# A change to a kernel

A Trainium2 kernel in raw Bass. Each change is traced through the code before it is run; then its result is given, and at the end why.

## The inputs

From the reference program:

~~~python
D_MODEL = 1024
BATCH = 1
SEQ = 512
DEPTH = 1
RET_HEADS = 4
RET_QK_DIM = 128
RET_V_DIM = 256
RET_CHUNK = 128
RET_QK_WIDTH = RET_HEADS * RET_QK_DIM
RET_V_WIDTH = RET_HEADS * RET_V_DIM
ROPE_BASE = 10000.0
SGU_GROUPS = 4
SGU_GROUP_DIM = 256
SGU_CHUNK = 128
SGU_WIDTH = SGU_GROUPS * SGU_GROUP_DIM
IN_WIDTHS = (RET_QK_WIDTH, RET_QK_WIDTH, RET_V_WIDTH, RET_V_WIDTH, SGU_WIDTH, SGU_WIDTH, D_MODEL, D_MODEL)
IN_WIDTH = 7168
IN_SPLITS = (512, 1024, 2048, 3072, 4096, 5120, 6144)
PEER_HEADS = 8
PEER_N_KEYS = 128
PEER_N_EXPERTS = PEER_N_KEYS * PEER_N_KEYS
PEER_KEY_DIM = 256
PEER_HALF = PEER_KEY_DIM // 2
PEER_TOPK = 16
PEER_TOKEN_BLOCK = 128
N_MOD = 6
EPS = 1e-6
_first_inputs = first_inputs
_narrow_inputs = first_inputs
CHUNK = 64
GDN_HEADS = 4
GDN_DK = 128
GDN_DV = 128
CONV_W = 4
GLA_HEADS = 4
GLA_DK = 64
GLA_DV = 128
GLA_RANK = 16
GLA_NORMALIZER = 16.0
HGRN_HEADS = 4
HGRN_EXPAND = 128
HGRN_DV = 128
LB_FLOOR = 1e-30
N_EXPERTS = 16
N_GROUPS = 4
def setup_inputs(seed=0):
    out = dict(first_inputs(seed))
    for name, value in second_inputs(seed + 1).items():
        if name != "x":
            out[name + "_2"] = value
    for name, value in third_inputs(seed + 2).items():
        if name != "x":
            out[name + "_3"] = value
    return out
def setup_inputs(seed=0):
    import zlib
    import numpy as np
    out = dict(_drawn_inputs(seed))
    spreads = {}
    factors = {}
    for name, (base, spread) in spreads.items():
        noise = np.random.default_rng([zlib.crc32(name.encode()), seed]).standard_normal(out[name].shape)
        drawn = base * np.exp(spread * noise) if base else spread * noise
        out[name] = __import__('jax').numpy.asarray(drawn.astype(out[name].dtype))
    for name, factor in factors.items():
        out[name] = (out[name] * factor).astype(out[name].dtype)
    return out
~~~

## The kernel

This version passes the check below. Parts that the changes do not touch are left out, as marked.

~~~python
from collections import namedtuple
from contextlib import ExitStack, contextmanager
from itertools import count
import numpy as np
import concourse.bass as bass
from concourse import mybir
F32 = mybir.dt.float32
U32 = mybir.dt.uint32
F32R = mybir.dt.float32r
ACT = mybir.ActivationFunctionType
ALU = mybir.AluOpType
AX = mybir.AxisListType
P = 128
SEQ = 512
NT = SEQ // P
D = 1024
KD = D // P
BANK = 512
# ... lines 19 to 28 left out
def stage(nc, name, *signals):
    sems = [nc.alloc_semaphore(f"{name}_{s}") for s in signals]
# ... lines 31 to 39 left out
def buffers(nc, **shapes):
    with ExitStack() as ctx:
        made = []
        for name, shape in shapes.items():
            shape, dtype = (shape, F32) if isinstance(shape, list) else shape
            made.append(place(nc, ctx, f"{name}_{next(NUMBERS)}", shape, dtype))
        yield made
# ... lines 47 to 50 left out
def over(nc, under, name, shape, dtype=F32):
# ... lines 52 to 54 left out
    half = cut.shape[1] // 2
# ... lines 56 to 58 left out
        c, half = divmod(core.loaded, 2)
# ... lines 60 to 69 left out
    first = core.taken
# ... lines 71 to 74 left out
    start, core.splits = core.splits, min(end, 2 * len(core.plan))
# ... lines 76 to 80 left out
def split_piece(nc, core, dve, c, half, cols=PIECE):
# ... lines 82 to 84 left out
        cols = core.plan[c][1][half].shape[1] * core.plan[c][1][half].shape[2]
# ... lines 86 to 93 left out
    cols = core.plan[c][1][half].shape[1] * core.plan[c][1][half].shape[2]
# ... lines 95 to 101 left out
    cols = core.plan[c][1][half].shape[1] * core.plan[c][1][half].shape[2]
# ... lines 103 to 125 left out
    for _ in range(number):
        next(steps, None)
def project(nc, core, name, xT, runs, kt=KD, loads=(), beside=None, aside=None, after=None, deferred=False):
# ... lines 129 to 284 left out
    def __init__(self, signals, tables, pe=None, act=None, dve=None, pool=None, loads=()):
        self.signals, self.tables, self.loads = signals, tables, loads
# ... lines 287 to 289 left out
        self.steps, self.done = part(eng, *sems) if part is not None else iter(()), 0
    def until(self, number):
        advance(self.steps, number - self.done)
        self.done = max(self.done, number)
    def rest(self):
        for _ in self.steps:
# ... lines 296 to 299 left out
    mine = lambda t: (2 * t, 2 * t + 1)
# ... lines 301 to 308 left out
    def copy(act, t, turned, copied):
        for n in mine(t):
            act.wait_ge(turned, n + 1)
            nc.scalar.copy(yT[0][transposed_bank(KD, n)], view(n)).then_inc(copied, 1)
# ... lines 313 to 319 left out
def project_along(nc, core, name, xT, runs, banks, side, kt=KD):
# ... lines 321 to 414 left out
        done = nc.vector.scalar_tensor_tensor(out[:, back:], u[:, 0:SEQ - back], tap(width - 1 - back), out[:, back:], ALU.mult, ALU.add)
# ... lines 416 to 425 left out
    for half in range(groups):
# ... lines 427 to 432 left out
    t, half = divmod(n, nf // 4)
# ... lines 434 to 436 left out
def copy_transposed(nc, core, act, nf, dst, transposed, copied=None):
    for n in range(NT * nf // 4):
        act.wait_ge(transposed, n + 1)
        done = nc.scalar.copy(dst[transposed_bank(nf, n)], transposed_view(core, n))
# ... lines 441 to 444 left out
        at = transposed_bank(nf, n)
        dve.wait_ge(copied, n + 1)
        nc.vector.tensor_tensor(parts[1][at], transposed_view(core, n), parts[0][at].bitcast(F32), ALU.subtract)
def transpose(nc, core, name, src, dst, nf=KD):
# ... lines 449 to 459 left out
def row_stats(nc, core, dve, src, mv, width, groups, first=0):
# ... lines 461 to 474 left out
def inverse_root(nc, core, pool, v, eps, ready, done, number=0):
# ... lines 476 to 479 left out
def norm(nc, core, name, src, dst, dstT, eps, rms, gain, shift, rows=()):
# ... lines 481 to 538 left out
def closing(nc, core, name, src, yT, how, x, h, eps, rms, gain, shift, loads=(), rows=()):
    first = take(core, name, 2)
# ... lines 541 to 718 left out
    rows = mod[:, 0:2, :].rearrange("p a f -> p (a f)")
# ... lines 720 to 817 left out
    signals = ("ada_used", "ada_landed0", "ada_landed1")
    def pool_part(pool, used, *landed):
        for n, (part, k) in enumerate(lines):
            if n >= 2:
                pool.wait_ge(used, n - 1)
            pool.dma_start(ring[:, n % 2, :], ada_lines(d, part, k)).then_inc(landed[n % 2], 16)
    def dve_part(dve, used, *landed):
        for n, (part, k) in enumerate(lines):
            dve.wait_ge(landed[n % 2], 16 * (n // 2 + 1))
            rows = mod[:, 2 * part:2 * part + 2, :].rearrange("p a f -> p (a f)")
            add_lines(nc, dve, rows, ring[:, n % 2, :], c_col[:, k:k + 1]).then_inc(used, 1)
            yield
# ... lines 830 to 834 left out
    H = RET_HEADS
    ra, rb, weights = core.row_b[:, 0:512], core.row_b[:, 512:1024], core.tmp
    decay = rot[:, :, 0:SEQ]
    rows = mod[:, 2:6, :].rearrange("p a f -> p (a f)")
    turned_bank = lambda n: core.ps[:, 4 + n % 2, :]
    loads = [(cosine[:], d["const_cos"]), (sine[:], d["const_sin"])]
    scores = lambda s: (core.ps[:, 0, :], core.ps[:, 1, 0:3 * P], core.ps[:, 2, 0:2 * P], core.ps[:, 1, 3 * P:4 * P])[s]
    turns = ((0, 1), (2, 2), (1, NT), (3, NT))
    out = lambda t: core.ps[:, 4 + t // 2, t % 2 * RET_DV:(t % 2 + 1) * RET_DV]
    signals = ("rotated", "transposed", "moved", "spread", "cleared", "decay_loaded", "scored", "weighted", "summed", "copied")
# ... lines 845 to 900 left out
    def pool_part(pool, loaded, rotated, transposed, moved, spread, cleared, decay_loaded, scored, weighted, summed, copied):
        pool.wait_ge(transposed, 2 * NT)
        pool.dma_start(decay, d["const_ret_decay"]).then_inc(decay_loaded, 16)
        yield
# ... lines 905 to 968 left out
    turn, copy, rest = turning(nc, core, y, yT, (4, 6))
    loads = [(core.row_a[:], d["ret_gn_g"][0, :].partition_broadcast(P)), (core.row_b[:], d["norm2_g"][0, :].partition_broadcast(P))]
    part = lambda g: y[:, g // RET_HEADS, (g % RET_HEADS) * RET_DV:(g % RET_HEADS + 1) * RET_DV]
    def pe_part(pe, loaded, gained, var_ready, root_ready, normed, turned, copied, cleared):
        for t in range(NT):
            pe.wait_ge(normed, t + 1)
            turn(pe, t, turned, cleared)
            yield
    def act_part(act, loaded, gained, var_ready, root_ready, normed, turned, copied, cleared):
        for t in range(NT):
            copy(act, t, turned, copied)
            yield
    def pool_part(pool, loaded, gained, var_ready, root_ready, normed, turned, copied, cleared):
        pool.wait_ge(loaded, 16 * len(loads))
        for t in range(2):
            nc.gpsimd.tensor_tensor(gate[:, t, :], gate[:, t, :], core.row_a[:], ALU.mult).then_inc(gained, 1)
        inverse_root(nc, core, pool, mv[:, :, 1:2], 1e-6, var_ready, root_ready)
        for t in range(2, NT):
            nc.gpsimd.tensor_tensor(gate[:, t, :], gate[:, t, :], core.row_a[:], ALU.mult).then_inc(gained, 1)
        yield
# ... lines 989 to 1013 left out
    turn, copy, rest = turning(nc, core, u, yT, (6, 4))
    loads = [(core.row_a[:], d["sgu_ln_g"][0, :].partition_broadcast(P)), (core.row_b[:], d["sgu_ln_b"][0, :].partition_broadcast(P)),
             (mixer_b[:], d["sgu_b_t"])]
    def pe_part(pe, loaded, masked, mixer_loaded, var_ready, root_ready, normed, mixed, gated, turned, copied, cleared):
        pe.wait_ge(masked, 1)
        for t in range(NT):
            pe.wait_ge(normed, t + 1)
            if t >= 2:
                pe.wait_ge(gated, t - 1)
            for g in range(SGU_GROUPS):
                mm = nc.tensor.matmul(mixed_at(t, g), mixer[:, g, :], gates[:, t, g * SGU_DIM:(g + 1) * SGU_DIM], start=True, stop=True)
            mm.then_inc(mixed, 1)
            yield
        for t in range(NT):
            pe.wait_ge(gated, NT)
            turn(pe, t, turned, cleared)
            yield
    def act_part(act, loaded, masked, mixer_loaded, var_ready, root_ready, normed, mixed, gated, turned, copied, cleared):
        for t in range(NT):
            copy(act, t, turned, copied)
            yield
    def pool_part(pool, loaded, masked, mixer_loaded, var_ready, root_ready, normed, mixed, gated, turned, copied, cleared):
        pool.dma_start(mixer[:], d["sgu_w_t"]).then_inc(mixer_loaded, 16)
        pool.wait_ge(mixer_loaded, 16)
        nc.gpsimd.affine_select(out=mixer[:], in_=mixer[:], compare_op=ALU.is_ge, fill=0.0, base=0,
                                pattern=[[0, SGU_GROUPS], [1, P]], channel_multiplier=-1).then_inc(masked, 1)
        inverse_root(nc, core, pool, mv[:, :, 1:2], 1e-6, var_ready, root_ready)
        yield
# ... lines 1042 to 1071 left out
    with buffers(nc, a=[P, NT, D], b=[P, NT, D], c=[P, NT, D]) as (a, b, c):
# ... lines 1073 to 1077 left out
        with buffers(nc, cosine=[P, NT, 64], sine=[P, NT, 64]) as (cosine, sine):
# ... lines 1079 to 1085 left out
        with buffers(nc, mixer=[P, SGU_GROUPS, P], mixer_b=[P, SGU_GROUPS]) as (mixer, mixer_b):
# ... lines 1087 to 1180 left out
    H, K, Q = UNIT_HEADS, TOPK, UNIT_PICKS
    rows = d["peer_uv"]
    gate2, product_tmp = mod[:, 5, :], mod[:, 4, :]
    first = take(core, "peer_q", UNITS)
# ... lines 1185 to 1192 left out
    with buffers(nc, qT=[P, PAIRS, SEQ], keysT=[P, PAIRS, PEER_KEYS], scores_even=[P, PAIRS, PEER_KEYS],
                 expert=([P, NT, PICKS], U32), sub_s=[P, UNIT_PAIRS, K], sub_i=([P, UNIT_PAIRS, K], U32), sub_f=[P, UNIT_PAIRS, K],
                 top_i=([P, H, K], U32), digit=([P, Q], U32), digit_f=[P, Q], key_f=[P, 2, Q], steps=[P, K],
                 total=[P, H], gates=[P, 2, PEER_HEADS, K], score=[P, PICKS], weight=[P, PICKS]) as (
            qT, keysT, scores_even, expert, sub_s, sub_i, sub_f, top_i, digit, digit_f, key_f, steps, total, gates, score, weight):
# ... lines 1198 to 1478 left out
                def early(batch):
                    for n in range(*EARLY_BATCHES[batch]):
                        dot(n)
# ... lines 1482 to 1578 left out
    with buffers(nc, mod=[P, 6, D], c_col=[P, KD]) as (mod, c_col):
# ... lines 1580 to 1600 left out
def strip(buf, s, lo=0, hi=None):
# ... lines 1602 to 1648 left out
def gated_heads(nc, core, y, gate, gain, width, before=None):
    f = y.shape[2]
    heads = f // width
    n = NT * heads
    mv = core.mv[:, 0:n, :]
    def pool_part(pool, var_ready, root_ready):
        inverse_root(nc, core, pool, mv[:, :, 1:2], 1e-6, var_ready, root_ready)
# ... lines 1656 to 1684 left out
GDN_HEADS, GDN_DK = 4, 128
LEVELS = 7
SMALL, SMALL_LEVELS = 32, 5
# ... lines 1688 to 1691 left out
def delta_scan(nc, core, d, qkvT, beta_row, g_row, g_tmp, dt_bias, a_rate, cols, masks, small_mask, u, vb, o, keys, attn, edge, diag, rhs):
    H, N = GDN_HEADS, 2 * GDN_HEADS
# ... lines 1694 to 1701 left out
    corners = [slice(SMALL * i, SMALL * (i + 1)) for i in range(P // SMALL)]
# ... lines 1703 to 1706 left out
    signals = ("picks", "squared", "unit_summed", "inverted", "rooted", "units_kept", "units_spread0", "units_spread1", "unit_scaled", "shifted", "logged", "rated", "scanned",
               "turned", "valued", "rows_kept", "spread0", "spread1", "edged", "decayed", "scored", "applied", "copied_blocks", "masked", "first", "scaled", "second", "updated",
               "widened", "gathered", "sided", "solved", "stored", "output", "copied")
# ... lines 1710 to 1738 left out
        for half in range(2):
# ... lines 1740 to 1859 left out
        for half in range(2):
# ... lines 1861 to 1874 left out
    def dve_part(dve, *sems):
# ... lines 1876 to 1935 left out
        for half in range(2):
# ... lines 1937 to 1968 left out
            for level in range(LEVELS):
# ... lines 1970 to 1977 left out
                for g in range(2):
# ... lines 1979 to 1982 left out
                    if level < SMALL_LEVELS:
# ... lines 1984 to 1986 left out
                        if level == SMALL_LEVELS - 1 and g == 1:
# ... lines 1988 to 1990 left out
                            done.then_inc(on.widened, 1)
# ... lines 1992 to 2012 left out
def keep_tokens(nc, core, d):
    def pool_part(pool, kept, zeroed):
        pool.dma_start(core.kept_h, core.h[:]).then_inc(kept, 16)
        nc.gpsimd.memset(core.one_row[:], 1.0)
        nc.gpsimd.memset(core.causal[:], 0.0)
        nc.gpsimd.memset(core.tile_row[:], 1.0).then_inc(zeroed, 1)
        pool.wait_ge(zeroed, 1)
        nc.gpsimd.affine_select(out=core.causal[:], in_=core.causal[:], compare_op=ALU.is_ge, fill=-1e30,
                                base=0, pattern=[[1, P]], channel_multiplier=-1)
        nc.gpsimd.memset(core.tile_row[:].rearrange("p (t n) -> p t n", t=NT)[:, :, 0], 0.0)
        pool.wait_ge(kept, 16)
    def dve_part(dve, kept, zeroed):
        yield
    return ("kept", "zeroed"), pool_part, dve_part, None, None
STASHED = ("ag", "bqk", "bv", "cf", "cq", "ci", "bg", "cg")
# ... lines 2028 to 2034 stand in the diff
            project(nc, core, "delta_in", core.hT, [
                ("aqkv", 3, "feature", ("conv", taps, None, 4, feature_tiles(qkvT))),
# ... lines 2037 to 2039 left out
        with buffers(nc, keys=[P, 2, PACKED], attn=[P, 2, PACKED], edge=[P, NT, P], diag=[P, 8, P], rhs=[P, 2, P]) as (
                keys, attn, edge, diag, rhs):
            stash = lambda name: (name, 1, "token" if name in ("ag", "bv", "ci") else "feature", ("stash", [core.stash[name]]))
            project_along(nc, core, "delta", core.hT, [stash("ag"), ("ma", 2, "token", ("act", ACT.Copy, columns(core.h))), stash("bqk"), stash("bv"),
                                                       stash("cf"), stash("cq"), stash("ci")], (6, 7),
                          delta_scan(nc, core, d, qkvT, beta_row, g_row, g_tmp, dt_bias, a_rate, cols, masks, small_mask, u, vb, o, keys, attn, edge, diag, rhs))
LAST = LEVELS
AHEAD = 3
DROPS = 4
# ... lines 2049 to 2055 stand in the diff
    pairs_of = lambda a, level: a.rearrange("p (b i) -> p b i", i=2 << level)
    older = lambda a, level: pairs_of(a, level)[:, :, 0:1 << level]
    newer = lambda a, level: pairs_of(a, level)[:, :, 1 << level:2 << level]
    close_set = lambda a, level: a.rearrange("p (b i) -> p b i", i=1 << level)
    far_pairs = [(s, t) for t in range(NT) for s in range(t)]
    FAR = len(far_pairs)
    steps = [(u, level) for u in range(len(units)) for level in (LAST, *range(LEVELS))]
    step_of = [step for step, (_, level) in enumerate(steps) if level != LAST]
# ... lines 2064 to 2072 stand in the diff
        far_spot = 4 if H == 1 else 3
        far_turns = [(n, part) for n in range(H) for part in range(2)]
        far_bank = lambda part: 5 + part if H == 1 else 5
        far_part = lambda part: slice(4 * part, min(4 * part + 4, FAR))
        def difference(eng, turn):
            u, level = steps[step_of[turn]]
            cum = units[u][3]
            last_old = pairs_of(cum, level)[:, :, (1 << level) - 1:1 << level]
            if level == 0:
# ... lines 2082 to 2089 stand in the diff
            pool.wait_ge(differed, 2)
            for turn in range(2, TURNS):
                u, level = steps[step_of[turn]]
                if turn >= DROPS:
                    pool.wait_ge(keyed, turn - DROPS + 1)
                if sums is not None and u:
                    pool.wait_ge(summed, u)
                difference(nc.gpsimd, turn).then_inc(differed, 1)
# ... lines 2098 to 2104 stand in the diff
                if level == LAST:
                    return
                turn = turn_of[step]
                heads, q, k, cum, last = units[u]
                if turn >= AHEAD:
                    dve.wait_ge(scored, step_of[turn - AHEAD] + 1)
                if 1 <= turn <= AHEAD:
                    dve.wait_ge(zeroed_keys, turn)
                dve.wait_ge(raised, turn + 1)
                if level:
                    nc.vector.tensor_tensor(older(keys[:, turn % AHEAD, :], level), older(drop[:, turn % DROPS, :], level), older(k, level), ALU.mult)
                nc.vector.tensor_tensor(close_set(queries[:, turn % AHEAD, :], level), newer(drop[:, turn % DROPS, :], level),
                                        newer(q, level), ALU.mult).then_inc(keyed, 1)
            def place_step(step):
# ... lines 2119 to 2140 stand in the diff
                for n, (s, t) in enumerate(far_pairs):
                    if t - s == 1:
                        done = nc.vector.tensor_copy(bias[:, n:n + 1], last[:, s:t])
                    else:
                        done = nc.vector.tensor_reduce(bias[:, n:n + 1], last[:, s:t], AX.X, ALU.add)
                dve.drain().then_inc(referred, 1)
            def far_keys(u):
                heads, q, k, cum, last = units[u]
                dve.wait_ge(raised_far, u + 1)
# ... lines 2150 to 2152 left out
                done.then_inc(far_ready, 1)
            difference(nc.vector, 0).then_inc(differed, 1)
            difference(nc.vector, 1).then_inc(differed, 1)
# ... lines 2156 to 2159 left out
            for step, (u, level) in enumerate(steps):
                spot = step % STEPS
# ... lines 2162 to 2167 left out
                if sums is not None and spot == 2 and u + 1 < len(units):
                    sums(dve, u + 1)
# ... lines 2170 to 2176 stand in the diff
                if level == LAST:
                    return
                turn = turn_of[step]
                act.wait_ge(differed, turn + 1)
# ... lines 2181 to 2183 left out
                done.then_inc(raised, 1)
            def raise_far(u):
                heads, q, k, cum, last = units[u]
                if u:
                    act.wait_ge(far_scored, 2 * H * u)
                act.wait_ge(referred, u + 1)
# ... lines 2190 to 2192 left out
                done.then_inc(raised_far, 1)
            def copy_far(u, n, part):
                act.wait_ge(far_scored, 2 * (H * u + n) + part + 1)
                if u:
                    act.wait_ge(output, u)
# ... lines 2198 to 2203 stand in the diff
                    done = nc.scalar.copy(o[:, :, col:col + P], core.ps[:, out_bank(u, n), :].rearrange("p (t f) -> p t f", t=NT))
                done.then_inc(stored, 1)
# ... lines 2206 to 2208 left out
            for step, (u, level) in enumerate(steps):
                spot = step % STEPS
                if step + 3 < len(steps):
                    raise_drop(step + 3)
                if spot == 0:
                    raise_far(u)
                if spot == 2 and u:
# ... lines 2216 to 2225 stand in the diff
                heads, q, k, cum, last = units[u]
                if step >= 2:
# ... lines 2228 to 2247 stand in the diff
                    for t in range(NT):
                        at = slice(t * P, (t + 1) * P)
                        nc.tensor.matmul(core.ps[:, out_bank(u, n), at], scores[:, u % 2, n, at], v[:, t, col:col + P], start=t == 0, stop=False)
            def score_far(u, n, part):
                r, rows, _ = units[u][0][n]
                number = 2 * (H * u + n) + part
                pe.wait_ge(far_ready, u + 1)
# ... lines 2255 to 2260 left out
            def apply_far(u):
# ... lines 2262 to 2266 left out
                mm.then_inc(output, 1)
            score(0)
            for step, (u, level) in enumerate(steps):
                spot = step % STEPS
# ... lines 2271 to 2282 left out
def gla_decay(nc, core, lr, qkT, w2, b2, logs, last):
    cum = core.tmp
    def pe_part(pe, spare, gated, shifted, logged):
        for u in range(2):
            nc.tensor.matmul(spare(u), w2[:, u * P:(u + 1) * P], lr[:], start=True, stop=True).then_inc(gated, 1)
    def act_part(act, gated, shifted, logged):
        for u in range(2):
            act.wait_ge(shifted, u + 1)
            nc.scalar.activation(cum[:, u, :], logs[:, u, :], ACT.Abs)
        act.drain()
        nc.scalar.activation(cum[:, 0:2, :], cum[:, 0:2, :], ACT.Exp, scale=-1.0)
        act.drain()
        nc.scalar.activation(cum[:, 0:2, :], cum[:, 0:2, :], ACT.Ln, bias=1.0).then_inc(logged, 1)
        yield
    def dve_part(spare):
        def part(dve, gated, shifted, logged):
            for u in range(2):
                dve.wait_ge(gated, u + 1)
                nc.vector.tensor_scalar(logs[:, u, :], spare(u), b2[:, u:u + 1], -1.0, ALU.add, ALU.mult).then_inc(shifted, 1)
# ... lines 2302 to 2312 left out
            for u in range(2):
                nc.vector.tensor_copy(last[:, u, :], cum[:, u, :].rearrange("p (t n) -> p t n", t=NT)[:, :, P - 1])
# ... lines 2315 to 2324 stand in the diff
    def act_part(act, differed, raised, bounded, logged, keyed):
        act.wait_ge(differed, 1)
        nc.scalar.activation(lb[:, EXP, :], lb[:, EXP, :], ACT.Exp).then_inc(raised, 1)
        yield
        act.wait_ge(bounded, 1)
        nc.scalar.activation(lb[:, LOG_LB, :], lb[:, TMP, :], ACT.Ln).then_inc(logged, 1)
        nc.scalar.activation(lb[:, LOG_REST, :], lb[:, REST, :], ACT.Ln).then_inc(logged, 1)
        yield
    def act_keys(act, come, differed, raised, bounded, logged, keyed):
        act.wait_ge(come, 16 * number)
        nc.scalar.activation(k[:], logs[:], ACT.Sigmoid, scale=-1.0).then_inc(keyed, 1)
        yield
        nc.scalar.activation(q[:], q[:], ACT.Silu).then_inc(keyed, 1)
        yield
    def dve_part(dve, differed, raised, bounded, logged, keyed):
        nc.vector.tensor_tensor(lb[:, EXP, :], lb[:, TMP, :], lb[:, TMP, :], ALU.subtract).then_inc(differed, 1)
        yield
        dve.wait_ge(raised, 1)
# ... lines 2343 to 2367 left out
def hgrn_decay(nc, core, logs, lb, last, tmp):
    H = 4
    def act_part(act, shifted, logged):
        nc.scalar.activation(tmp[:], logs[:], ACT.Abs)
        act.drain()
        nc.scalar.activation(tmp[:], tmp[:], ACT.Exp, scale=-1.0)
        act.drain()
        nc.scalar.activation(tmp[:], tmp[:], ACT.Ln, bias=1.0).then_inc(logged, 1)
        yield
        for h in range(H):
            act.wait_ge(shifted, h + 1)
            nc.scalar.activation(tmp[:, h, :], logs[:, h, :], ACT.Abs, bias=lb[:, MINUS_LOG_LB, h:h + 1])
        act.drain()
        nc.scalar.activation(tmp[:], tmp[:], ACT.Exp, scale=-1.0)
        act.drain()
        nc.scalar.activation(tmp[:], tmp[:], ACT.Ln, bias=1.0).then_inc(logged, 1)
        yield
    def dve_part(dve, shifted, logged):
# ... lines 2386 to 2389 left out
        for h in range(H):
            nc.vector.tensor_scalar(logs[:, h, :], logs[:, h, :], lb[:, LOG_REST, h:h + 1], None, ALU.add).then_inc(shifted, 1)
# ... lines 2392 to 2404 left out
def hgrn_sums(nc, dve, core, logs, last, h):
    dve.drain()
    nc.vector.tensor_tensor_scan(logs[:, h, :], core.tile_row[:], logs[:, h, :], 0.0, ALU.mult, ALU.add)
# ... lines 2408 to 2416 stand in the diff
def branch_features(nc, core, o, gate, gain, share, oT, squash_share, tables, loads, ahead, bound=None):
    heads = GDN_HEADS
    mv = core.mv[:, 0:NT * heads, :]
    bank = lambda t: core.ps[:, 4 + t, :]
    view = lambda t: bank(t).rearrange("p (f t) -> p f t", f=4)
    signals = ("squashed", "var_ready", "root_ready", "normed", "turned", "copied", "come")
# ... lines 2423 to 2425 left out
    def pe_part(pe, loaded, squashed, var_ready, root_ready, normed, turned, copied, come, *more):
        for t in range(NT):
            pe.wait_ge(normed, t + 1)
            for f in range(4):
                mm = nc.tensor.transpose(bank(t)[:, f * P:(f + 1) * P], o[:, t, f * P:(f + 1) * P], core.ident[:])
            mm.then_inc(turned, 1)
            yield
    def act_part(act, loaded, squashed, var_ready, root_ready, normed, turned, copied, come, *more):
# ... lines 2434 to 2442 left out
        for t in range(NT):
            act.wait_ge(turned, t + 1)
            nc.scalar.copy(oT[0][:, :, t * P:(t + 1) * P], view(t)).then_inc(copied, 1)
# ... lines 2446 to 2452 left out
    def pool_part(pool, loaded, squashed, var_ready, root_ready, normed, turned, copied, come, *more):
        inverse_root(nc, core, pool, mv[:, :, 1:2], 1e-6, var_ready, root_ready)
        for dst, src in ahead:
            pool.dma_start(dst, src).then_inc(come, 16)
        if ahead:
            pool.wait_ge(come, 16 * len(ahead))
        yield
    def dve_part(dve, loaded, squashed, var_ready, root_ready, normed, turned, copied, come, *more):
# ... lines 2461 to 2486 left out
def second_mixer(nc, core, d):
    with buffers(nc, o=[P, NT, SEQ], gain=[P, P], lr=[16, SEQ]) as (o, gain, lr):
        def close(name, gain_name, gate_name, runs, out_plan, squash_share, ahead=(), bound=None, decay=None):
# ... lines 2490 to 2496 left out
                        aside=decay(gate) if decay is not None else None, deferred=bound is not None)
        stash = lambda name: (name, 1, "token", ("stash", [core.stash[name]]))
# ... lines 2499 to 2517 stand in the diff
                loads=[(core.h[:], core.kept_h)], rows=[(core.row_a[:], d["ln1_g_2"][0]), (core.row_b[:], d["ln1_b_2"][0])])
EXPERTS, GROUPS, MEMBERS, FF = 16, 4, 4, 256
def choose_experts(nc, core, d, combine, chosen):
    first = take(core, "router", 1)
    start = plan_splits(core, 2 * core.taken)
    n = NT * GROUPS
    with buffers(nc, score_row=[EXPERTS, SEQ], score=[P, NT, EXPERTS], sel=[P, NT, EXPERTS], bias=[P, EXPERTS], pair_sums=[P, n, 6], best=[P, n], beats=[P, n, 4, 4],
                 same=[P, n, 4, 4], rank=[P, n, 4], g_rank=[P, n], total=[P, NT], before=[P, 4, 4]) as (
            score_row, score, sel, bias, pair_sums, best, beats, same, rank, g_rank, total, before):
        with stage(nc, "choose", "loaded", "squashed", "turned") as (block, loaded, squashed, turned):
            @block.sync
            def _(sp):
                sp.dma_start(bias[:], d["router_bias_2"].partition_broadcast(P)).then_inc(loaded, 16)
# ... lines 2531 to 2551 left out
            def ranks(dve, values, out, count, lists):
                mine = values.unsqueeze(3).to_broadcast([P, lists, count, count])
# ... lines 2554 to 2598 left out
    with buffers(nc, before=[P, P], resets=[P, NT, EXPERTS], order=[P, NT, EXPERTS], number=[P, EXPERTS], whole=([P, EXPERTS], U32),
                 tiles=[P, EXPERTS], base=[P, EXPERTS], place_f=[P, NT, EXPERTS], mine=[P, NT, EXPERTS], part=[P, NT, EXPERTS],
                 row_f=[P, NT, 2], slot_steps=[P, ROW_TILES], piece_steps=[P, PIECES], reached=[P, ROW_TILES, EXPERTS],
                 owner=[P, ROW_TILES]) as (
            before, resets, order, number, whole, tiles, base, place_f, mine, part, row_f, slot_steps, piece_steps, reached, owner), \
# ... lines 2604 to 2677 left out
    turn = {piece: n for n, piece in enumerate(taken)}
    with buffers(nc, combine=[P, NT, EXPERTS], chosen=[P, NT, EXPERTS], rows_of=([P, NT, 2], U32), share_of=[P, NT, 2],
                 pieces_of=([P, ROW_TILES, PIECES], U32)) as (combine, chosen, rows_of, share_of, pieces_of):
# ... lines 2681 to 2948 left out
S_HEADS, S_HEADDIM, S_GROUPS = 16, 64, 4
# ... lines 2950 to 2962 left out
    def pool_part(pool, loaded, spread0, spread1, spread2, edged, decayed, scored, applied, summed, finished):
        spread = (spread0, spread1, spread2)
        for h in range(heads):
            if h >= ROW_SLOTS:
                pool.wait_ge(decayed, h - ROW_SLOTS + 1)
            pool.dma_start(row[:, h % ROW_SLOTS, :], rows[h, :].partition_broadcast(P)).then_inc(spread[h % ROW_SLOTS], 16)
        yield
# ... lines 2970 to 2989 left out
    def act_part(act, loaded, spread0, spread1, spread2, edged, decayed, scored, applied, summed, finished):
        for h in range(heads):
            act.wait_ge(edged, h + 1)
            if h >= 3:
                act.wait_ge(summed, h - 2)
            decay_strips(nc, row[:, h % ROW_SLOTS, :], edges(h), lambda s: bias(h, s), weights[:, h % 3])
            act.drain().then_inc(decayed, 1)
            yield
# ... lines 2998 to 3028 left out
    def pe_part(pe, loaded, squashed, var_ready, root_ready, normed, turned, copied, cleared):
        for t in range(NT):
            pe.wait_ge(normed, t + 1)
            turn(pe, t, turned, cleared)
            yield
    def act_part(act, loaded, squashed, var_ready, root_ready, normed, turned, copied, cleared):
        for t in range(NT):
            nc.scalar.activation(gate[:, t, :], gate[:, t, :], func).then_inc(squashed, 1)
            yield
        for t in range(NT):
            copy(act, t, turned, copied)
            yield
    def pool_part(pool, loaded, squashed, var_ready, root_ready, normed, turned, copied, cleared):
        for q in range(2):
            inverse_root(nc, core, pool, mv[:, 2 * heads * q:2 * heads * (q + 1), 1:2], 1e-6, var_ready, root_ready, q)
            yield
# ... lines 3045 to 3084 left out
    def act_part(act, rows_ready, shifted, logged, raised):
        act.wait_ge(shifted, 2)
        nc.scalar.activation(sum_row[:], f_row[:], ACT.Abs)
        nc.scalar.activation(cs_row[:], dt_row, ACT.Abs)
        act.drain()
        nc.scalar.activation(sum_row[:], sum_row[:], ACT.Exp, scale=-1.0)
        nc.scalar.activation(cs_row[:], cs_row[:], ACT.Exp, scale=-1.0)
        nc.scalar.activation(a_rate[:], a_rate[:], ACT.Exp)
        act.drain()
        nc.scalar.activation(sum_row[:], sum_row[:], ACT.Ln, bias=1.0).then_inc(logged, 1)
        nc.scalar.activation(cs_row[:], cs_row[:], ACT.Ln, bias=1.0)
        act.drain().then_inc(logged, 1)
        yield
        act.wait_ge(raised, 1)
        nc.scalar.activation(sum_row[:], sum_row[:], ACT.Exp)
        yield
# ... lines 3101 to 3244 left out
DOWN_ORDER = (0, 1, 2, 3, 5, 4)
# ... lines 3246 to 3423 left out
def plan_three(d):
# ... lines 3425 to 3440 left out
    tiles = lambda lo, hi: rows[lo * P:hi * P, :].rearrange("(k p) n -> p k n", p=P)
# ... lines 3442 to 3445 left out
def build(nc, d, out):
    core = Core()
    core.plan, core.loaded, core.taken, core.splits = plan_one(d) + plan_two(d) + plan_three(d), 0, 0, 0
    with ExitStack() as ctx:
# ... lines 3450 to 3471 left out
        with stage(nc, "start", "zeroed") as (block, zeroed):
            @block.gpsimd
            def _(pool):
                nc.gpsimd.memset(core.minus_half[:], -0.5)
                nc.gpsimd.memset(core.ones[:], 1.0)
                nc.gpsimd.memset(core.ident[:], 0.0).then_inc(zeroed, 1)
# ... lines 3478 to 3492 left out
        core.stash = {name: nc.dram_tensor(f"stash_{name}", (P, NT, BANK), F32, kind="Internal").ap() for name in STASHED}
# ... lines 3494 to 3498 left out
def constants():
# ... lines 3500 to 3504 left out
    lag = np.arange(SEQ)[None, :] - np.arange(P)[:, None]
    decay = np.where(lag[:, None, :] >= 0, gamma[None, :, None] ** np.maximum(lag, 0)[:, None, :], 0.0)
    row = np.arange(P)
# ... lines 3508 to 3514 stand in the diff
            "const_ret_decay": decay.astype(np.float32)}
def column_tiles(v):
    return np.ascontiguousarray(v.reshape(-1, P).T)
# ... lines 3518 to 3522 left out
def laid_out(inputs):
# ... lines 3524 to 3535 left out
    into = np.concatenate([a.pop("w_gate_2")[0], a.pop("w_up_2")[0]], -1).reshape(EXPERTS, KD, P, 2 * FF)
# ... lines 3537 to 3539 left out
    w2, w3 = a["w_in_2"][0], a["w_in_3"][0]
# ... lines 3541 to 3566 left out
~~~

## The check

Each version is built for the chip and then run in the instruction-level simulator with its race detector on. The run must end, and the outputs must be finite and agree with the reference within bounds. A version can fail by a data race, a semaphore race, a deadlock, NaN or inf, wrong values, a read of memory that it has not written, or a refusal by the build. The simulator fills memory that was never written with NaN and refuses most reads of bytes that still belong to an earlier tile. The race detector takes semaphore waits and drains, with what follows from them, as order. Queue order serves between TensorE's matmuls and transposes, except in the row-tile case below; on another engine it does not order a compute instruction's write after an earlier compute instruction's read, whatever the distance. It also counts as data races, when nothing orders them, two engines on one PSUM bank and 32-partition quadrant, reads included; two matmuls from different row tiles of one tiling mode into one bank and quadrant; and two Pool instructions in which different Q7 cores both read or both write the same 16 partitions, the cores being counted from each operand's start partition. A wait on an engine's compute instruction covers its earlier compute instructions. Most reads of SBUF or PSUM bytes last written under another tensor's name are refused, padding included.

## Change 1, to the kernel above

~~~diff
--- before.py
+++ after.py
@@ -2028,7 +2028,7 @@
 def delta_branch(nc, core, d, lr, o):
     H = GDN_HEADS
     with buffers(nc, qkvT=[P, 3 * H, SEQ], beta_row=[H, SEQ], g_row=[H, SEQ], g_tmp=[H, SEQ], dt_bias=[H, 1], a_rate=[H, 1],
-                 cols=[P, 3, H, NT], masks=[P, LEVELS, P], small_mask=[P, SMALL_LEVELS, SMALL]) as (
+                 cols=[P, 3, H, NT], masks=[P, LEVELS, P], small_mask=[P, SMALL_LEVELS + 1, SMALL]) as (
             qkvT, beta_row, g_row, g_tmp, dt_bias, a_rate, cols, masks, small_mask):
         u, vb = core.x[:, :, 0:H * P], core.x[:, :, H * P:2 * H * P]
         with buffers(nc, taps=[P, 4, 3 * H]) as (taps,):
@@ -2049,7 +2049,7 @@
 GLA_ORDER = {"first": [1], "pe": [0, 1, 3, 5, 7, 9, 11, 13], "dve": [16], "act": [4, 8, 12, 16]}
 HGRN_ORDER = {"cast": [1, 2], "first": [3, 6], "pe": [4, 6, 9, 12, 16, 20, 24, 28], "dve": [27], "act": [11, 14, 26, 30]}
 STEPS = LEVELS + 1
-def channel_decay(nc, core, name, units, v, o, masks, runs, tables, sums=None):
+def channel_decay(nc, core, name, units, v, o, small_mask, runs, tables, sums=None):
     H = len(units[0][0])
     HALF = SEQ // 2
     tiles = lambda a: a.rearrange("p (t n) -> p t n", t=NT)
@@ -2064,9 +2064,10 @@
     turn_of = {step: turn for turn, step in enumerate(step_of)}
     TURNS = len(step_of)
     drop = over(nc, core.row_a, f"{name}_drop", [P, DROPS, SEQ])
-    with buffers(nc, keys=[P, AHEAD, SEQ], queries=[P, AHEAD, HALF], scores=[P, 2, H, SEQ], q_tile=[P, SEQ], far=[P, FAR, P],
-                 bias=[P, FAR], cross=[P, H, FAR, P]) as (keys, queries, scores, q_tile, far, bias, cross):
-        signals = ("zeroed_keys", "zeroed_scores", "summed", "differed", "raised", "keyed", "scored", "placed", "referred", "raised_far", "far_ready",
+    corners = [slice(SMALL * i, SMALL * (i + 1)) for i in range(P // SMALL)]
+    with buffers(nc, keys=[P, AHEAD, SEQ], queries=[P, AHEAD, HALF], scores=[P, 2, H, SEQ], small=[P, 2, H, NT * SMALL], q_tile=[P, SEQ], far=[P, FAR, P],
+                 bias=[P, FAR], cross=[P, H, FAR, P]) as (keys, queries, scores, small, q_tile, far, bias, cross):
+        signals = ("zeroed_keys", "zeroed_scores", "summed", "differed", "raised", "keyed", "scored", "placed", "widened", "referred", "raised_far", "far_ready",
                    "far_scored", "crossed", "output", "stored")
         out_bank = lambda u, n: (0, 7)[(u + n) % 2]
         score_bank = lambda step: 1 + H * (step % 2)
@@ -2082,8 +2083,9 @@
                 return eng.tensor_tensor(newer(drop[:, turn % DROPS, :], 0), newer(cum, 0), last_old, ALU.subtract)
             return eng.tensor_tensor(pairs_of(drop[:, turn % DROPS, :], level), pairs_of(cum, level),
                                      last_old.to_broadcast([P, SEQ >> (level + 1), 2 << level]), ALU.subtract)
-        def pool_part(pool, loaded, zeroed_keys, zeroed_scores, summed, differed, raised, keyed, scored, placed, referred, raised_far, far_ready,
+        def pool_part(pool, loaded, zeroed_keys, zeroed_scores, summed, differed, raised, keyed, scored, placed, widened, referred, raised_far, far_ready,
                   far_scored, crossed, output, stored):
+            nc.gpsimd.memset(small[:], 0.0).then_inc(zeroed_scores, 1)
             nc.gpsimd.memset(scores[:, 0], 0.0).then_inc(zeroed_scores, 1)
             for turn in range(1, AHEAD + 1):
                 nc.gpsimd.memset(keys[:, turn % AHEAD, :], 0.0).then_inc(zeroed_keys, 1)
@@ -2098,7 +2100,7 @@
                 if turn == 4:
                     nc.gpsimd.memset(scores[:, 1], 0.0).then_inc(zeroed_scores, 1)
             yield
-        def dve_part(dve, loaded, zeroed_keys, zeroed_scores, summed, differed, raised, keyed, scored, placed, referred, raised_far, far_ready,
+        def dve_part(dve, loaded, zeroed_keys, zeroed_scores, summed, differed, raised, keyed, scored, placed, widened, referred, raised_far, far_ready,
                   far_scored, crossed, output, stored):
             def key_step(step):
                 u, level = steps[step]
@@ -2119,22 +2121,28 @@
                 u, level = steps[step]
                 dve.wait_ge(scored, step + 1)
                 if step % STEPS == 0:
-                    dve.wait_ge(zeroed_scores, min(u + 1, 2))
+                    dve.wait_ge(zeroed_scores, min(u + 2, 3))
                     if u >= 2:
                         dve.wait_ge(output, u - 1)
+                        dve.wait_ge(widened, u - 1)
                 else:
                     dve.wait_ge(placed, step)
+                first = score_bank(step)
+                come = core.ps[:, first:first + H, :].rearrange("p n (t c) -> p (n t) c", t=NT)
                 if level == LAST:
-                    for n in range(H):
-                        done = nc.vector.copy_predicated(tiles(scores[:, u % 2, n, :]), core.ident[:].bitcast(U32).unsqueeze(1).to_broadcast([P, NT, P]),
-                                                         tiles(core.ps[:, score_bank(step) + n, :]))
+                    mask = small_mask[:, SMALL_LEVELS, :].bitcast(U32).unsqueeze(1).to_broadcast([P, H * NT, SMALL])
+                    done = nc.vector.copy_predicated(small[:, u % 2].rearrange("p n (t c) -> p (n t) c", t=NT), mask, come[:, :, 0:SMALL])
+                elif level < SMALL_LEVELS:
+                    half = 1 << level
+                    into = small[:, u % 2].rearrange("p n (t b i) -> p (n t) b i", t=NT, i=2 * half)[:, :, :, half:2 * half]
+                    mask = newer(small_mask[:, level, :], level).bitcast(U32).unsqueeze(1).to_broadcast([P, H * NT, SMALL // (2 * half), half])
+                    done = nc.vector.copy_predicated(into, mask, come[:, :, 0:SMALL // 2].rearrange("p t (b i) -> p t b i", i=half))
                 else:
                     half = 1 << level
-                    into = scores[:, u % 2].rearrange("p n (t b i) -> p (n t) b i", t=NT, i=2 * half)[:, :, :, half:2 * half]
-                    mask = newer(masks[:, level, :], level).bitcast(U32).unsqueeze(1).to_broadcast([P, H * NT, P // (2 * half), half])
-                    first = score_bank(step)
-                    come = core.ps[:, first:first + H, :].rearrange("p n (t c) -> p (n t) c", t=NT)[:, :, 0:P // 2].rearrange("p t (b i) -> p t b i", i=half)
-                    done = nc.vector.copy_predicated(into, mask, come)
+                    into = scores[:, u % 2].rearrange("p n (t c) -> p (n t) c", t=NT)
+                    for n in range(P // (2 * half)):
+                        rows = slice(2 * half * n, 2 * half * n + half)
+                        done = nc.vector.tensor_copy(into[rows, :, rows.stop:rows.stop + half], come[rows, :, half * n:half * (n + 1)])
                 done.then_inc(placed, 1)
             def refer(u):
                 last = units[u][4]
@@ -2170,7 +2178,7 @@
                     dve.drain().then_inc(summed, 1)
                 place_step(step)
                 yield
-        def act_part(act, loaded, zeroed_keys, zeroed_scores, summed, differed, raised, keyed, scored, placed, referred, raised_far, far_ready,
+        def act_part(act, loaded, zeroed_keys, zeroed_scores, summed, differed, raised, keyed, scored, placed, widened, referred, raised_far, far_ready,
                   far_scored, crossed, output, stored):
             def raise_drop(step):
                 u, level = steps[step]
@@ -2198,6 +2206,14 @@
                 mine = far_part(part)
                 width = mine.stop - mine.start
                 nc.scalar.copy(cross[:, n, mine, :], core.ps[:, far_bank(part), 0:width * P].rearrange("p (n t) -> p n t", n=width)).then_inc(crossed, 1)
+            def widen(u):
+                act.wait_ge(placed, STEPS * u + 1 + SMALL_LEVELS)
+                if u >= 2:
+                    act.wait_ge(output, u - 1)
+                for at in corners:
+                    done = nc.scalar.copy(scores[at, u % 2].rearrange("p n (t c) -> p (n t) c", t=NT)[:, :, at],
+                                          small[at, u % 2].rearrange("p n (t c) -> p (n t) c", t=NT))
+                done.then_inc(widened, 1)
             def finish(u):
                 act.wait_ge(output, u + 1)
                 for n, (_, _, col) in enumerate(units[u][0]):
@@ -2216,10 +2232,12 @@
                     finish(u - 1)
                 if far_spot < spot <= far_spot + 2 * H:
                     copy_far(u, *far_turns[spot - far_spot - 1])
+                if spot == STEPS - 1:
+                    widen(u)
                 yield
             finish(len(units) - 1)
             yield
-        def pe_part(pe, loaded, zeroed_keys, zeroed_scores, summed, differed, raised, keyed, scored, placed, referred, raised_far, far_ready,
+        def pe_part(pe, loaded, zeroed_keys, zeroed_scores, summed, differed, raised, keyed, scored, placed, widened, referred, raised_far, far_ready,
                   far_scored, crossed, output, stored):
             def score(step):
                 u, level = steps[step]
@@ -2228,20 +2246,32 @@
                     pe.wait_ge(placed, step - 1)
                 if level == LAST:
                     for t in range(NT):
-                        at = slice(t * P, (t + 1) * P)
-                        for n, (r, rows, _) in enumerate(heads):
-                            mm = nc.tensor.matmul(core.ps[:, score_bank(step) + n, at], k[r:r + rows, at], q[r:r + rows, at], start=True, stop=True)
+                        for at in corners:
+                            mine = slice(t * P + at.start, t * P + at.stop)
+                            for n, (r, rows, _) in enumerate(heads):
+                                mm = nc.tensor.matmul(core.ps[at, score_bank(step) + n, t * P:t * P + SMALL], k[r:r + rows, mine], q[r:r + rows, mine],
+                                                      start=True, stop=True, tile_position=(r, at.start))
                 else:
                     turn = turn_of[step]
                     pe.wait_ge(keyed, turn + 1)
                     near = keys[:, turn % AHEAD, :] if level else k
+                    close = queries[:, turn % AHEAD, :]
                     for t in range(NT):
-                        for n, (r, rows, _) in enumerate(heads):
-                            mm = nc.tensor.matmul(core.ps[:, score_bank(step) + n, t * P:t * P + P // 2], near[r:r + rows, t * P:(t + 1) * P],
-                                                  queries[r:r + rows, turn % AHEAD, t * P // 2:(t + 1) * P // 2], start=True, stop=True)
+                        if level < SMALL_LEVELS:
+                            for i, at in enumerate(corners):
+                                lo = t * P // 2 + i * SMALL // 2
+                                for n, (r, rows, _) in enumerate(heads):
+                                    mm = nc.tensor.matmul(core.ps[at, score_bank(step) + n, t * P:t * P + SMALL // 2],
+                                                          near[r:r + rows, t * P + at.start:t * P + at.stop], close[r:r + rows, lo:lo + SMALL // 2],
+                                                          start=True, stop=True, tile_position=(r, at.start))
+                        else:
+                            for n, (r, rows, _) in enumerate(heads):
+                                mm = nc.tensor.matmul(core.ps[:, score_bank(step) + n, t * P:t * P + P // 2], near[r:r + rows, t * P:(t + 1) * P],
+                                                      close[r:r + rows, t * P // 2:(t + 1) * P // 2], start=True, stop=True)
                 mm.then_inc(scored, 1)
             def apply(u):
                 pe.wait_ge(placed, STEPS * (u + 1))
+                pe.wait_ge(widened, u + 1)
                 if u >= 3 - H:
                     pe.wait_ge(stored, u + H - 2)
                 for n, (_, _, col) in enumerate(units[u][0]):
@@ -2315,10 +2345,10 @@
             yield
         return part
     return ("gated", "shifted", "logged"), None, dve_part, act_part, pe_part
-def gla_branch(nc, core, o, masks, qkT, v, last, runs):
+def gla_branch(nc, core, o, small_mask, qkT, v, last, runs):
     cum = core.tmp
     units = [([(0, 64, 2 * u * P), (64, 64, (2 * u + 1) * P)], qkT[:, u, :], qkT[:, 2 + u, :], cum[:, u, :], last[:, u, :]) for u in range(2)]
-    channel_decay(nc, core, "gla", units, v, o, masks, runs, GLA_ORDER)
+    channel_decay(nc, core, "gla", units, v, o, small_mask, runs, GLA_ORDER)
 LB, LOG_LB, MINUS_LOG_LB, REST, LOG_REST, EXP, TMP = range(7)
 def hgrn_bound(nc, core, k, q, logs, lb, number):
     H = 4
@@ -2408,9 +2438,9 @@
     dve.drain()
     nc.vector.tensor_copy(last[:, h, :], logs[:, h, :].rearrange("p (t n) -> p t n", t=NT)[:, :, P - 1])
     dve.drain()
-def hgrn_branch(nc, core, o, masks, q, k, logs, v, last, runs):
+def hgrn_branch(nc, core, o, small_mask, q, k, logs, v, last, runs):
     units = [([(0, P, h * P)], q[:, h, :], k[:, h, :], logs[:, h, :], last[:, h, :]) for h in range(4)]
-    channel_decay(nc, core, "hgrn", units, v, o, masks, runs, HGRN_ORDER, lambda dve, h: hgrn_sums(nc, dve, core, logs, last, h))
+    channel_decay(nc, core, "hgrn", units, v, o, small_mask, runs, HGRN_ORDER, lambda dve, h: hgrn_sums(nc, dve, core, logs, last, h))
 BRANCH_FEATURES = {"pe": [0, 0, 0, 0, 0, 0, 2, 3, 3, 4, 4, 4, 4, 4, 4, 4], "dve": [4, 5, 9], "act": [1, 1, 3, 4, 6, 6, 6, 6]}
 GLA_FEATURES = {"pe": [0, 0, 0, 0, 0, 0, 2, 3], "dve": [5], "act": [2, 3, 5, 6]}
 HGRN_FEATURES = {"pe": [0, 0, 0, 0, 0, 0, 2, 3], "dve": [5], "act": [1, 1, 3, 4]}
@@ -2499,19 +2529,19 @@
         early = lambda name: (name, 1, "token", ("act", ACT.Copy, columns(core.h)))
         share = lambda name: (name, 1, "token", ("act", ACT.Sigmoid, lambda t, j: columns(core.h)(t, 1)))
         delta_branch(nc, core, d, lr, o)
-        with buffers(nc, masks=[P, LEVELS, P], qkT=[P, 4, SEQ], v=[P, NT, SEQ], w2=[16, 256], b2=[P, 2], logs=[P, 2, SEQ], last=[P, 2, NT]) as (
-                masks, qkT, v, w2, b2, logs, last):
+        with buffers(nc, small_mask=[P, SMALL_LEVELS + 1, SMALL], qkT=[P, 4, SEQ], v=[P, NT, SEQ], w2=[16, 256], b2=[P, 2], logs=[P, 2, SEQ], last=[P, 2, NT]) as (
+                small_mask, qkT, v, w2, b2, logs, last):
             close("gdn", "gdn_norm_2", "ag", [stash("bg"), stash("cg")], "br_a", True,
-                  [(qkT[:], core.stash["bqk"]), (v[:], core.stash["bv"]), (w2[:], d["gla_w2_2"][0]), (b2[:], d["gla_b2_c_2"]), (masks[:], d["const_levels"])],
+                  [(qkT[:], core.stash["bqk"]), (v[:], core.stash["bv"]), (w2[:], d["gla_w2_2"][0]), (b2[:], d["gla_b2_c_2"]), (small_mask[:], d["const_small"])],
                   decay=lambda gate: gla_decay(nc, core, lr, qkT, w2, b2, logs, last))
-            gla_branch(nc, core, o, masks, qkT, v, last, [early("mb")])
-        with buffers(nc, masks=[P, LEVELS, P], q=[P, 4, SEQ], logs=[P, 4, SEQ], v=[P, NT, SEQ], k=[P, 4, SEQ], last=[P, 4, NT], lb=[P, 7, 4]) as (
-                masks, q, logs, v, k, last, lb):
-            inputs = [(logs[:], core.stash["cf"]), (q[:], core.stash["cq"]), (v[:], core.stash["ci"]), (masks[:], d["const_levels"])]
+            gla_branch(nc, core, o, small_mask, qkT, v, last, [early("mb")])
+        with buffers(nc, small_mask=[P, SMALL_LEVELS + 1, SMALL], q=[P, 4, SEQ], logs=[P, 4, SEQ], v=[P, NT, SEQ], k=[P, 4, SEQ], last=[P, 4, NT], lb=[P, 7, 4]) as (
+                small_mask, q, logs, v, k, last, lb):
+            inputs = [(logs[:], core.stash["cf"]), (q[:], core.stash["cq"]), (v[:], core.stash["ci"]), (small_mask[:], d["const_small"])]
             close("gla", "gla_norm_2", "bg", [share("mb")], "br_b", False, inputs,
                   bound=(hgrn_bound(nc, core, k, q, logs, lb, len(inputs)), (lb[:, TMP, :], d["hgrn_lb_c_2"])),
                   decay=lambda gate: hgrn_decay(nc, core, logs, lb, last, gate))
-            hgrn_branch(nc, core, o, masks, q, k, logs, v, last, [early("mc")])
+            hgrn_branch(nc, core, o, small_mask, q, k, logs, v, last, [early("mc")])
         close("hgrn", "hgrn_norm_2", "cg", [share("mc")], "br_c", False)
     with buffers(nc, yT=([P, 2, KD, SEQ], F32R)) as (yT,):
         closing(nc, core, "out2", core.x, two_parts(yT), ("axpy", ALPHA), core.h, core.x, 1e-5, False, core.row_a[:], core.row_b[:],
@@ -3508,7 +3538,8 @@
     levels = [(row[:, None] // (2 * b) == row[None, :] // (2 * b)) & (row[:, None] % (2 * b) < b) & (row[None, :] % (2 * b) >= b)
               for b in (2 ** n for n in range(LEVELS))]
     order = np.arange(MEMBERS)
-    small = np.concatenate([np.stack(levels, 1)[SMALL * i:SMALL * (i + 1), 0:SMALL_LEVELS, SMALL * i:SMALL * (i + 1)] for i in range(P // SMALL)], 0)
+    kinds = np.stack(levels[0:SMALL_LEVELS] + [np.eye(P, dtype=bool)], 1)
+    small = np.concatenate([kinds[SMALL * i:SMALL * (i + 1), :, SMALL * i:SMALL * (i + 1)] for i in range(P // SMALL)], 0)
     later = {"const_levels": np.stack(levels, 1), "const_small": small, "const_before": order[None, :] < order[:, None]}
     later = {k: np.ascontiguousarray(v).astype(np.float32) for k, v in later.items()}
     return {**later, "const_cos": tokens(np.cos(ang)), "const_sin": tokens(np.sin(ang)),
~~~

### Trace

Step 1. Hunks in diff order.
- delta_branch: `small_mask` grows from 5 to 6 kinds, 640 to 768 bytes per partition.
- channel_decay signature: `masks` becomes `small_mask`.
- Buffers: new `small=[P, 2, H, NT * SMALL]`, new `corners`, new signal `widened`.
- Pool: a memset of `small` increments `zeroed_scores` before `scores[:, 0]` does.
- DVE `place_step`: wait counts shifted, `widened` wait added; LAST and levels 0 to 4 go to `small`, levels 5 and 6 go to `scores` by plain copies.
- ACT: `widen(u)` copies corners of `small` to `scores` at spot 7.
- PE: LAST and levels 0 to 4 use 32-column tiles with `tile_position=(r, at.start)`; `apply` waits for `widened`.
- gla/hgrn branches: parameter rename; loads take `const_small` in place of `const_levels`.
- constants: `const_small` gets a sixth kind, the identity.

Step 2. Constant and its shape. `kinds` stacks five levels and `np.eye` on axis 1, giving (128, 6, 128). Each corner slice is (32, 6, 32), and four concatenate to (128, 6, 32). All three `small_mask` buffers are [P, 6, 32], so each printed load matches. The delta load itself and the delta uses of `small_mask` are left out; the printed guard there is `level < SMALL_LEVELS`, and indices 0 to 4 keep their content. Row 32i+a, column c of the constant is levels[32i+a, 32i+c], the corner-relative layout.

Step 3. Signals against parameters. The tuple puts `widened` between `placed` and `referred`; all four parts do the same after `loaded`. No semaphore is swapped.

Step 4. Does the compact query index select the right columns? Queries hold 64 of 128 positions per tile. Corner i of tile t starts at `lo = t * P // 2 + i * SMALL // 2`: for t=1, i=2 this is 64+32=96. Token positions 192 to 223 at level 4 (half=16) have newer positions 208 to 223. Earlier blocks give 192/2=96 newer entries, so 96 to 111 are those 16. Level 0 gives the same boundary. Since 2*half is at most 32, no block crosses a corner. The keys slice is 192 to 223. This agrees.

Step 5. DVE operands in `place_step`. For H=2, level 1: `small[:, u % 2]` is [128, 2, 128], regrouped as [128, 8, 8, 4], and the slice 2:4 gives [128, 8, 8, 2]. The mask `newer` of 32 columns gives [128, 8, 2], broadcast to [128, 8, 8, 2]. `come[:, :, 0:16]` gives [128, 8, 8, 2]. Level 4 gives [128, 8, 1, 16] on all three. LAST gives [128, 8, 32] on all three. PSUM is read as fp32, and only one tensor input is in PSUM. Strides merge: 4*32=128 in `small`, 4*128=512 in PSUM.

Step 6. Are the PSUM bytes read all written? At LAST the four corners write partitions 0-31, 32-63, 64-95 and 96-127, columns t*128 to t*128+31. Small levels write 16 columns, and 16 are read. Every matmul has `start=True` and nothing accumulates, so clearing bits over bank and quadrant does no harm; the Trainium skill's PSUM page says only bits are cleared, not data.

Step 7. Plain copies. Level 5, half 32: n=0 takes rows 0:32, destination columns 32:64, source columns 0:32; n=1 takes rows 64:96, destination 96:128, source 32:64. Level 6 takes rows 0:64, destination 64:128, source 0:64. The old mask demanded older rows and newer columns inside one block, exactly these rectangles. Stale newer entries in `keys` only affect rows not copied. With the four diagonal corners, the upper triangle is fully covered. The lower part off the corners stays at the memset zeros; corner lower halves carry zeros from `small`.

Step 8. Row tiles for GLA. Head 0 has r=0 and bank `score_bank`, head 1 has r=64 and `score_bank + 1`. Even steps use banks 1 and 2, odd steps 3 and 4. Bank 1 and bank 3 see only row tile 0, banks 2 and 4 only row tile 64. Can the finer column tiles bring two row tiles into one bank and quadrant? No, r is tied to n, and n to the bank. Positions (0 or 64, 0/32/64/96) match operand and output start partitions, as the Trainium skill's tensor page requires. HGRN uses 128 rows at (0, 32j).

Step 9. PSUM reuse. `pe.wait_ge(placed, step - 1)` frees the bank that step-2 used: score(2) waits for placed 1, and the place of step 0 gives 1. For multi-instruction levels the increment sits on the last copy, which covers the earlier one.

Step 10. Zeroing. Pool increments `zeroed_scores` to 1 for `small`, 2 for scores 0, 3 for scores 1 (at turn 4). DVE waits for min(u+2, 3): u=0 waits 2, u=1 waits 3, later 3. The third increment keeps its position, so no new cycle forms. `small` is written under its own name before the predicated copies.

Step 11. Does `widen` wait far enough? It waits for placed 8u+6. Step 8u gives 8u+1 for LAST, and level 4 is step 8u+5, giving 8u+6. All `small` writes of the unit are done. ACT's write of `scores` after Pool's memset follows through DVE's wait at spot 0. DVE may write level 5 or 6 during the ACT copies: rows 0:32 columns 32:64 against 0:32 columns 0:32, disjoint bytes; level 6 rows 32:64 columns 64:128 against 32:64, also disjoint.

Step 12. Reuse over units, HGRN u=2. DVE waits for `output` 1 and `widened` 1 before writing `small[:, 0]`: unit 0's ACT reads are complete. `widen(2)` waits for `output` 1, so PE's reads of `scores[:, 0]` are past, and PE had waited for `widened` 1, which also orders ACT's own earlier write. u=3 uses 2 and 2. `apply(u)` waits for placed 8(u+1) and widened u+1, so both writers are covered.

Step 13. Could the new waits close a cycle? ACT reaches `widen(0)` at its ninth advance, having issued `raise_drop(10)`. It needs placed 6, hence score(5), which uses keys already raised. In GLA, a run copy sits at ACT 12 and so follows `widen(0)`; PE entries 11 and later may need that copy, but score(5) must precede PE's step 7 on any lookahead of one or more. The PE loop body is left out. `finish(u-1)` at spot 2 needs output u, hence widened u, issued one unit earlier at spot 7. The last widen, u=3, precedes the last `finish`. DVE's wait for widened u-1 refers to a unit two back. No cycle appears.

Step 14. Operands and space. `widen` reads and writes SBUF at starts 0, 32, 64, 96 with matching shapes [32, 4H, 32]. GLA drops 3584 bytes and adds 768+2048; HGRN adds 768+1024; both shrink. Delta grows by 128 bytes; its total cannot be formed. A use of `masks` in a left-out line of channel_decay cannot be excluded.

Step 15. Weighing. No fault was found. The riskiest new access is ACT's corner write to `scores` beside DVE and PE; it closes by `act.wait_ge(placed, STEPS * u + 1 + SMALL_LEVELS)`, `act.wait_ge(output, u - 1)` and `pe.wait_ge(widened, u + 1)`. The remaining doubt lies in the builder's acceptance of 64-row by 32-column tiles and the left-out PE order. The forecast is a pass.

Verdict before the run: it passes the check (chance of passing: 84 in 100).

### Result

The version passed the check. It also gave the right result on a Trainium2 chip.

## Why change 1 passed

A near version failed with a data race:

~~~text
RaceCondition: Single-core race (core 0)
WRITE(scores_72) without proper synchronization with prior op WRITE(scores_72) which is DVE instruction #3199, but this WRITE is only synchronized with DVE instructions through #3198.
Prior Instruction I-18115 : DVE CopyPredicated wait:S[gla_placed]>=6 out=[dt.float32@scores_72_set+32:[[2048, 128], [64, 16], [1, 32]]] in=[dt.uint32@masks_59_set+672:[[896, 128], [0, 8], [64, 2], [1, 32]], dt.float32@psum_set+512:[[4096, 128], [128, 8], [1, 64]]]  update:S[gla_placed]++1
Current Instruction I-18239 : ACT TensorCopy out=[dt.float32@scores_72_set+65568:[[2048, 32], [128, 8], [1, 32]]] in=[dt.float32@small_73_set+16384:[[512, 32], [1, 256]]] 
~~~

From that version to this one (the hunks that bear on the fault; 4 others are left out):

~~~diff
--- before.py
+++ after.py
@@ -2133,10 +2133,15 @@
                     mask = small_mask[:, SMALL_LEVELS, :].bitcast(U32).unsqueeze(1).to_broadcast([P, H * NT, SMALL])
                     done = nc.vector.copy_predicated(small[:, u % 2].rearrange("p n (t c) -> p (n t) c", t=NT), mask, come[:, :, 0:SMALL])
+                elif level < SMALL_LEVELS:
+                    half = 1 << level
+                    into = small[:, u % 2].rearrange("p n (t b i) -> p (n t) b i", t=NT, i=2 * half)[:, :, :, half:2 * half]
+                    mask = newer(small_mask[:, level, :], level).bitcast(U32).unsqueeze(1).to_broadcast([P, H * NT, SMALL // (2 * half), half])
+                    done = nc.vector.copy_predicated(into, mask, come[:, :, 0:SMALL // 2].rearrange("p t (b i) -> p t b i", i=half))
                 else:
-                    half, size = 1 << level, SMALL if level < SMALL_LEVELS else P
-                    into = (small if level < SMALL_LEVELS else scores)[:, u % 2].rearrange("p n (t b i) -> p (n t) b i", t=NT, i=2 * half)[:, :, :, half:2 * half]
-                    mask = newer((small_mask if level < SMALL_LEVELS else masks)[:, level, :], level).bitcast(U32).unsqueeze(1).to_broadcast(
-                        [P, H * NT, size // (2 * half), half])
-                    done = nc.vector.copy_predicated(into, mask, come[:, :, 0:size // 2].rearrange("p t (b i) -> p t b i", i=half))
+                    half = 1 << level
+                    into = scores[:, u % 2].rearrange("p n (t c) -> p (n t) c", t=NT)
+                    for n in range(P // (2 * half)):
+                        rows = slice(2 * half * n, 2 * half * n + half)
+                        done = nc.vector.tensor_copy(into[rows, :, rows.stop:rows.stop + half], come[rows, :, half * n:half * (n + 1)])
                 done.then_inc(placed, 1)
             def refer(u):
~~~

The place most easily broken is `scores`, which ACT's `widen` and DVE's `place_step` both fill in the same unit. `act.wait_ge(placed, STEPS * u + 1 + SMALL_LEVELS)` covers DVE only through level 4, so levels 5 and 6 run unordered with ACT's corner copies. What keeps this correct is that they share no bytes: DVE copies `come` into `into[rows, :, rows.stop:rows.stop + half]`. At level 5 that is rows 0:32 with columns 32:64 and rows 64:96 with columns 96:128. At level 6 it is rows 0:64 with columns 64:128. ACT writes the four diagonal 32 by 32 corners.

The near version used one `copy_predicated` over all 128 partitions. Its output, `scores_72_set+32:[[2048, 128], [64, 16], [1, 32]]`, is columns 32:64 of each 64, the level-5 write. ACT's output starts at 65568 = 32 * 2048 + 32, so rows 32:64, columns 32:64. ACT was ordered through DVE #3198 and the write is #3199.

The deciding rule comes from the message: to the race detector, a predicated copy counts as a write of its whole output pattern, masked elements included. Whether the near version would harm a chip is not run; this version's chip result was right.

The trace in hindsight. Steps 7 and 11 decided it: step 7 gave the exact rectangles of the plain copies, and step 11 saw that level 5 or 6 may run beside ACT and compared bytes. The message confirms that no order exists there. Step 15 names the right access, but the waits it lists do not separate ACT from levels 5 and 6; the row-limited copies of step 7 do. Step 13 rested on the left-out PE loop body, step 2 on the left-out delta load, and step 14 left open a hidden use of `masks`. The pass settles these for the built program, along with the builder's acceptance of the 64-row by 32-column tiles.

To carry over. When one engine fills part of a tile beside another engine's masked copy with no wait between them, compare the full output pattern of the masked copy, not its set mask bits; the race detector counts the whole pattern as written.
